# A change to a kernel

A Trainium2 kernel in raw Bass. Each change is traced through the code before it is run; then its result is given, and at the end why.

## The inputs

From the reference program:

~~~python
D_MODEL = 1024
BATCH = 1
SEQ = 512
DEPTH = 1
N_HEADS = 8
N_KV_HEADS = 2
HEAD_DIM = 64
GQA_GROUP = N_HEADS // N_KV_HEADS
ATTN_DIM = N_HEADS * HEAD_DIM
KV_DIM = N_KV_HEADS * HEAD_DIM
WINDOW = 128
ATTN_BLOCK = 128
ROT_DIM = HEAD_DIM // 4
ROPE_THETA = 500000.0
CONV_DIM = D_MODEL // 2
CONV_WIDTH = 3
SPLIT_SIZES = (ATTN_DIM, KV_DIM, KV_DIM, CONV_DIM, CONV_DIM, CONV_DIM, D_MODEL, D_MODEL)
PROJ_WIDTH = sum(SPLIT_SIZES)
SPLIT_POINTS = tuple(int(v) for v in np.cumsum(SPLIT_SIZES)[:-1])
N_GROUPS = 4
EXPERTS_PER_GROUP = 8
N_EXPERTS = N_GROUPS * EXPERTS_PER_GROUP
TOP_K = 2
D_FF_EXPERT = D_MODEL // 4
MOE_BLOCK = 128
NORM_EPS = 1e-6
MASK_VALUE = -1e30
DEPTH_2 = 2
ROPE_DIM = HEAD_DIM // 4
Q_BLOCK = 128
D_FF = 4 * D_MODEL
A_HEADS = 8
A_NOPE = HEAD_DIM - ROPE_DIM
A_KV_RANK = 256
IDX_HEADS = 8
IDX_DIM = 64
TOPK_MAX = 256
B_HEADS = 8
C_HEADS = 16
C_KV_GROUPS = 2
C_HPG = C_HEADS // C_KV_GROUPS
CMP_LEN = 32
CMP_STRIDE = 16
CMP_HIDDEN = 2 * HEAD_DIM
def setup_inputs(seed=0):
    out = dict(first_inputs(seed))
    for name, value in second_inputs(seed + 1).items():
        if name != "x":
            out[name + "_2"] = value
    return out
def setup_inputs(seed=0):
    import zlib
    import numpy as np
    out = dict(_drawn_inputs(seed))
    spreads = {}
    factors = {'q_norm_g': 6.533,
     'k_norm_g': 6.849,
     'attn_sink': 8.0,
     'b_router_group': 7.468,
     'b_router_expert': 4.617,
     'attn_norm_2': 3.842,
     'a_kv_norm_2': 8.0,
     'a_kidx_norm_2': 6.146,
     'c_b_gate_2': 18.426,
     'c_pe_k_2': 134.875,
     'c_pe_v_2': 188.552,
     'final_norm_2': 22.824,
     'mlp_norm_2': 4.717}
    for name, (base, spread) in spreads.items():
        noise = np.random.default_rng([zlib.crc32(name.encode()), seed]).standard_normal(out[name].shape)
        drawn = base * np.exp(spread * noise) if base else spread * noise
        out[name] = __import__('jax').numpy.asarray(drawn.astype(out[name].dtype))
    for name, factor in factors.items():
        out[name] = (out[name] * factor).astype(out[name].dtype)
    return out
~~~

## The kernel

This version passes the check below. Parts that the changes do not touch are left out, as marked.

~~~python
import concourse.bass as bass
from concourse import mybir
from concourse.alu_op_type import AluOpType as ALU
from contextlib import ExitStack
import numpy as np
F32 = mybir.dt.float32
F32R = mybir.dt.float32r
I32 = mybir.dt.int32
ACT = mybir.ActivationFunctionType
X = mybir.AxisListType.X
P = 128
T = 512
NT = T // P
D = 1024
KD = D // P
HD = 64
# ... lines 17 to 25 left out
NB = E + SPILL
TABW = 40
F = 4096
# ... lines 29 to 34 stand in the diff
SLOT = 4096
GELU_C = float((2 / np.pi) ** 0.5)
# ... lines 37 to 46 left out
CONVW, CONVB = 48, 60
# ... lines 48 to 86 left out
    for kind, e in order + [("down", EIGHTHS - 1)]:
# ... lines 88 to 92 left out
JOBS, WIDTH = {}, {}
_at = 0
for _n, _w in (("vec", 1),
# ... lines 96 to 98 left out
               ("norm2", KD), ("ai", NT), ("ax", NT), ("aq", NT), ("bv", NT), ("turn_small", 4), ("kh", 4), ("vh", NT),
# ... lines 100 to 106 stand in the diff
TAIL = {"wo": 1, "ao": 3, "mlp0": 4, "no": 5}
SPLIT_NORMS = (3, 4, 5)
# ... lines 109 to 125 left out
        for kind, e, first in MLP_STEPS:
# ... lines 127 to 142 left out
    last = b - (NB - 2)
# ... lines 144 to 148 left out
def weight_plan(w):
    plan = []
    def kview(a):
        return a.rearrange("(k p) n -> p k n", p=P)
    def cols(name, a, c0, c1, last=None):
        plan.append((name, [(0, KD * (c1 - c0), c1 - c0, 0, c1 - c0, kview(a)[:, :, c0:c1])], last))
    def whole(name, src, last=None):
        plan.append((name, [(0, SLOT, SLOT // src.shape[1], 0, SLOT // src.shape[1], src)], last))
    w_in = w["w_in"][0]
    for name, c0, c1, last in (("q", 0, 512, "q+3"), ("kv", 512, 768, "kv+3"), ("cc", 1280, 1792, "cc+3"),
                               ("cx", 1792, 2304, "cx+3"), ("cb", 768, 1280, "cb+3"),
                               ("ga0", 2304, 2816, "ga+3"), ("ga1", 2816, 3328, "ga+7"),
                               ("gc0", 3328, 3840, "gc+3"), ("gc1", 3840, 4352, "gc+7")):
# ... lines 162 to 179 left out
        for kind, e, _ in MLP_STEPS:
# ... lines 181 to 186 left out
    for name, c0, c1 in (("nk", 1024, 1536), ("nv", 1536, 1840), ("nq0", 0, 512), ("nq1", 512, 1024)):
# ... lines 188 to 194 stand in the diff
    return plan
def build(nc, w, out):
    ctx = ExitStack()
    with ctx:
# ... lines 199 to 206 left out
        def sem(name):
            return ctx.enter_context(nc.semaphore(name))
# ... lines 209 to 213 left out
        tok = sb("tok", [P, NT, D])
# ... lines 215 to 219 left out
        vec_rows = sb("vec_rows", [64, P])
        vec = sb("vec", [P, 64])
        pe_rows = sb("pe_rows", [32, P])
        stat = sb("stat", [P, 3, 256])
        small = sb("small", [P, 512])
# ... lines 225 to 230 left out
        def prm(name):
            return par[:, PAR[name][0]:PAR[name][1]]
# ... lines 233 to 258 left out
        moe_parts = (("logit", 144), ("w1", 512), ("w2", 512), ("w3", 512), ("oh1", 128), ("oh2", 128), ("asg", 128),
                    ("rank", 128), ("cnt", 32), ("spill", 32), ("incl", 32), ("obase", 32), ("s", 256), ("xg", 2048),
                    ("xT", 2048), ("sg", 512), ("hid", 512), ("hidT", 512), ("y", 2048), ("picked", NT * D))
        a2 = carve(moe_parts)
        a3 = carve((("bv", 2048), ("bqT", 2048), ("bkT", 2048), ("aqT", 2048), ("kiT", 512), ("krT", 512),
# ... lines 264 to 270 stand in the diff
        w_lo = [over(f"w_lo{i}", [P, 2048], "big", 8192 + 2048 * i) for i in range(2)]
        hid_hi = [over(f"hid_hi{i}", [P, UP_JOBS, T], *at) for i, at in enumerate((("tok", 0), ("big", 12288)))]
# ... lines 273 to 278 stand in the diff
        sumsq_ready = sem("sumsq_ready")
# ... lines 280 to 294 left out
        out_taken = [sem(f"out_taken{i}") for i in range(2)]
# ... lines 296 to 324 left out
        gelu_in = sem("gelu_in")
        gelu_sig = sem("gelu_sig")
        gelu_out = sem("gelu_out")
# ... lines 328 to 332 left out
        hidden_part = sem("hidden_part")
# ... lines 334 to 339 stand in the diff
        items = []
# ... lines 341 to 383 left out
        first_fox, first_nsa = n_band, n_band + 16 * NT
        qT2 = a4["qT"].rearrange("p (j n) -> p j n", j=8)
        kv2 = a4["kv"].rearrange("p (t n) -> p t n", t=NT)
# ... lines 387 to 401 stand in the diff
            for branch in range(2):
                for t in range(NT):
                    n = (t + 1) * P
                    items.append(dict(kind="pair", head=h, branch=branch, t=t, n=n, blocks=list(range(t + 1)), mask=cmask(t),
                                      gate=gate2[:, t, h * 3 + 1 + branch:h * 3 + 2 + branch],
# ... lines 407 to 412 stand in the diff
        yrow = small[:, 0:8].bitcast(I32)
        trow = small[:, 8:16].bitcast(I32)
# ... lines 415 to 422 left out
        negsink = small[:, 240:248]
# ... lines 424 to 442 left out
        def cpart(k):
            return a4["hid"][:, 128 * k:128 * k + 128]
        def rows(a):
            return a.rearrange("(k p) -> k p", p=P)
# ... lines 447 to 451 left out
        router_w3 = prm("router_w").rearrange("p (k n) -> p k n", k=KD)
        loads = [(const[:, :], w["constants"]),
# ... lines 454 to 460 stand in the diff
                 (prm("router_b")[:, G:G + E], everywhere(w["b_router_expert"][0])),
                 (prm("final"), everywhere(w["final_norm_2"])), (prm("sink"), everywhere(w["attn_sink"][0])),
                 (prm("forget_b"), everywhere(w["ab_b_forget_2"][0])),
                 (prm("ckv_gain"), everywhere(w["a_kv_norm_2"][0])),
                 (prm("kidx_gain"), everywhere(w["a_kidx_norm_2"][0])), (prm("gate_b"), everywhere(w["c_b_gate_2"][0])),
# ... lines 466 to 474 stand in the diff
        in_ring = [n for n in names if n != "experts"]
        slot_of = {n: i % RING for i, n in enumerate(in_ring)}
# ... lines 477 to 483 left out
        def slot(name):
            return ring[:, slot_of[name], :]
# ... lines 486 to 494 left out
        def product(eng, n, i=0):
            eng.wait_ge(proj_ready, i * 10 + (n + 1))
        def copied(eng, n, i=0):
            eng.wait_ge(proj_evacuated[n % 2], i * 5 + (n // 2 + 1))
        def copied_all(eng, name, count):
            for n in range(max(0, count - 2), count):
                copied(eng, JOBS[name] + n)
        def bank(n):
            return psA[n % 2]
# ... lines 504 to 515 left out
        def shifted(n, dst, copy, eng):
            product(eng, n)
            copy(dst[0:HD, :], bank(n)[0:HD, :])
            copy(dst[HD:P, 0:T - 1], bank(n)[HD:P, 1:T]).then_inc(proj_evacuated[n % 2], 1)
# ... lines 520 to 598 left out
        def _(pool):
# ... lines 600 to 653 left out
            for name in ("nk", "nv", "nq0", "nq1"):
# ... lines 655 to 661 stand in the diff
        @block.tensor
        def _(pe):
            def need(name):
                pe.wait_ge(w_arrived[slot_of[name]], arrived_at[name])
            def begin(n, i=0):
                if isinstance(i, int) and n // 2 + 5 * i <= 0:
                    return bank(n)
                pe.wait_ge(proj_evacuated[n % 2], i * 5 + n // 2)
                return bank(n)
            def turn(n, sources, i=0):
                o = begin(n, i)
                for c, a in enumerate(sources):
                    k = a.shape[0]
                    ins = pe.transpose(o[:, c * P:c * P + k], a, ident[0:k, 0:k])
                ins.then_inc(proj_ready, 1)
# ... lines 677 to 687 left out
            def feature_major(first, name, some=range(4)):
                need(name)
                s = slot(name)
                for m in some:
                    o = begin(first + m)
                    for k in range(KD):
                        ins = pe.matmul(o[:, :], s[:, k * 512 + m * P:k * 512 + (m + 1) * P], hT[:, k, :],
                                        start=(k == 0), stop=(k == KD - 1))
                    ins.then_inc(proj_ready, 1)
# ... lines 697 to 706 left out
            def normed_in(n):
                if n in SPLIT_NORMS:
                    pe.wait_ge(normed_lo, 2 * NT * (SPLIT_NORMS.index(n) + 1))
                    pe.wait_ge(normed_hi, 2 * NT * (SPLIT_NORMS.index(n) + 1))
                else:
                    for half in range(2):
# ... lines 713 to 731 stand in the diff
                                                stop=(c == len(it["scores"]) - 1))
# ... lines 733 to 742 left out
                    if first <= k < first + count:
                        it = items[k]
                        pe.wait_ge(turned_copied, k + 1)
                        if k >= 2:
                            pe.wait_ge(out_taken[k % 2], k // 2)
                        o, pt = psO[k % 2], PT[k % 2]
                        nb = len(it["blocks"])
# ... lines 750 to 756 stand in the diff
                                                start=(b == 0), stop=(b == nb - 1))
                        ins.then_inc(values_ready, 1)
            def attended(count):
                for k in (count - 2, count - 1):
                    pe.wait_ge(out_taken[k % 2], k // 2 + 1)
# ... lines 762 to 822 left out
            for c in range(2):
                feature_major(JOBS["ga"] + 4 * c, f"ga{c}")
            pe.wait_ge(heads_ready, 1)
# ... lines 826 to 833 stand in the diff
            for c in range(4):
                turn(JOBS["turn_o0"] + c, [tok[:, t, c * P:(c + 1) * P] for t in range(NT)])
# ... lines 836 to 839 left out
            for m in range(KD):
                for c, (name, src) in enumerate((("ap", attnT), ("cp", conv))):
# ... lines 842 to 846 left out
                    ins.then_inc(proj_ready, 1)
# ... lines 848 to 850 left out
# ... lines 851 to 856 stand in the diff
                    ins = pe.matmul(o[:, t * 36:(t + 1) * 36], hT[:, k, t * P:(t + 1) * P], router_w[:, k, :],
                                    start=(k == 0), stop=(k == KD - 1))
            ins.then_inc(proj_ready, 1)
# ... lines 860 to 941 left out
            for t in range(1, NT):
                for h in range(8):
                    n, r = JOBS["index"] + 8 * (t - 1) + h, 64 * (h % 2)
                    pe.matmul(begin(n)[:, 0:(t + 1) * P], qiT[r:r + 64, h // 2, t * P:(t + 1) * P],
                              kiT[r:r + 64, 0:(t + 1) * P], start=True, stop=True).then_inc(proj_ready, 1)
            feature_major(JOBS["bq"], "bq")
            for j in range(4):
# ... lines 949 to 957 stand in the diff
            mlp(0)
            split_token_major("nk", "nk", 0)
# ... lines 960 to 962 left out
            def turn_twice(n, sources):
                o = begin(n)
                for c, a in enumerate(sources):
                    k = a.shape[0]
                    for half in range(2):
                        ins = pe.matmul(o[HD * half:HD * (half + 1), c * P:c * P + k], a, ident[0:k, 0:k],
# ... lines 969 to 1011 stand in the diff
        def _(act):
            chain = [0]
            def link(ins):
                chain[0] += 1
                ins.then_inc(act_chain, 1)
                act.wait_ge(act_chain, chain[0])
            def A(o, i, f, **kw):
                return nc.scalar.activation(o, i, f, **kw)
            def evac(n, o, width=512, f=ACT.Copy, **kw):
                product(act, n)
                A(o, bank(n)[:, 0:width], f, **kw).then_inc(proj_evacuated[n % 2], 1)
# ... lines 1023 to 1043 left out
            def norm(n):
# ... lines 1045 to 1051 left out
                if n == 1:
                    act.wait_ge(normed, NT * 2)
# ... lines 1054 to 1061 stand in the diff
                        if k >= 2:
                            act.wait_ge(values_ready, k - 1)
                        n = P * len(items[k]["blocks"])
                        A(PT[k % 2][:, 0:n], psT[k % 2][:, 0:n], ACT.Copy).then_inc(turned_copied, 1)
                    if i < first + count:
                        it = items[i]
                        act.wait_ge(masked, i + 1)
                        if i >= 3:
                            act.wait_ge(turned, i - 2)
                            if items[i - 3]["kind"] == "cmp":
                                act.wait_ge(factor_ready, i - 2)
                        if it["kind"] == "cmp":
                            A(PR[i % 3][:, 0:256], S[i % 2][:, 0:256], ACT.Exp).then_inc(probs_ready, 1)
                        else:
                            if it["kind"] == "band":
                                A(esink[:, i:i + 1], prm("sink")[:, it["head"]:it["head"] + 1], ACT.Exp,
                                  bias=negm[:, i:i + 1])
                            A(PR[i % 3][:, 0:it["n"]], S[i % 2][:, 0:it["n"]], ACT.Exp, bias=negm[:, i:i + 1],
                              scale=-1.0, accum_out=sums[:, i:i + 1]).then_inc(probs_ready, 1)
# ... lines 1081 to 1102 left out
            def mlp(l):
                for kind, e, first in MLP_STEPS:
                    for half in range(2):
                        if kind == "up":
                            for f in range(2 * half, 2 * half + 2):
# ... lines 1108 to 1111 left out
                                A(S[f % 2], bank(n)[:, :], ACT.Relu).then_inc(proj_evacuated[n % 2], 1)
                                copied(act, n)
                                A(hid_hi[e % 2][:, f, :], S[f % 2], ACT.Square).then_inc(hidden_hi, 1)
                        elif e == EIGHTHS - 1 and half:
                            norm({0: 4, 1: 6}[l])
# ... lines 1117 to 1122 stand in the diff
            norm(0)
            for t in range(NT):
# ... lines 1125 to 1127 left out
                A(v1[:, t, :], bank(n)[:, P:2 * P], ACT.Copy).then_inc(proj_evacuated[n % 2], 1)
# ... lines 1129 to 1131 left out
            A(qss[:, 0:40], qss[:, 0:40], ACT.Sqrt).then_inc(head_root, 1)
            for m in range(KD):
# ... lines 1134 to 1142 stand in the diff
            norm(1)
            act.wait_ge(logits_shifted, 1)
            A(gexp, gexp, ACT.Exp).then_inc(logits_exp, 1)
            A(pexp, pexp, ACT.Exp).then_inc(logits_exp, 1)
            def hidden_out(p, i, ahead):
                n = moe_product(p, i, "hidden", ahead)
                product(act, n, i)
                A(ehidT[:, (p + ahead) % 2, :], bank(n)[:, 0:F_E], ACT.Copy).then_inc(proj_evacuated[n % 2], 1)
# ... lines 1151 to 1211 left out
            A(ncum[0:8, :], bank(n)[0:8, :], ACT.Copy).then_inc(proj_evacuated[n % 2], 1)
# ... lines 1213 to 1217 left out
            for m in range(4):
                evac(JOBS["bq"] + m, bqT[:, m, :], scale=SCALE)
# ... lines 1220 to 1227 stand in the diff
            mlp(0)
# ... lines 1229 to 1232 left out
            for half in range(2):
                for t in range(NT):
# ... lines 1235 to 1237 left out
                    else:
                        product(act, n)
                        A(kv2[:, t, 664:768], bank(n)[:, 0:104], ACT.Copy)
                        A(gate2[:, t, :], bank(n)[:, 104:152], ACT.Copy).then_inc(proj_evacuated[n % 2], 1)
                then_split(SPLIT_AT["nv"] + half)
            for c in range(2):
# ... lines 1244 to 1268 stand in the diff
        def _(dve):
            chain = [0]
            def link(ins):
                chain[0] += 1
                ins.then_inc(dve_chain, 1)
                dve.wait_ge(dve_chain, chain[0])
            def tt(o, a, b, op):
                return nc.vector.tensor_tensor(o, a, b, op)
            def ts(o, a, s1, s2=None, op0=ALU.mult, op1=None):
                if op1 is None:
                    return nc.vector.tensor_scalar(o, a, s1, None, op0)
                return nc.vector.tensor_scalar(o, a, s1, s2, op0, op1)
            def evac_to(n):
                product(dve, n)
                return bank(n)
# ... lines 1284 to 1342 left out
            def attention(first, count, meanwhile=None):
                for i in range(first, first + count + 3):
                    if i < first + count:
                        it = items[i]
                        dve.wait_ge(scores_ready, i + 1)
                        if i >= 2:
                            dve.wait_ge(probs_ready, i - 1)
                        if it["kind"] == "cmp":
                            s3 = S[i % 2][:, 0:256].rearrange("p (j n) -> p j n", j=8)
                            st = cmpst[:, it["index"], :]
                            link(tt(s3, psS[i % 2][:, 0:256].rearrange("p (j n) -> p j n", j=8),
                                    cmpmask[:, it["t"], :].unsqueeze(1).broadcast_to([P, 8, 32]), ALU.add))
                            link(nc.vector.tensor_reduce(st, s3, X, ALU.max))
                            tt(s3, s3, st.unsqueeze(2).broadcast_to([P, 8, 32]), ALU.subtract).then_inc(masked, 1)
                        else:
                            floor = negsink[:, it["head"]:it["head"] + 1] if it["kind"] == "band" else 3e38
                            nc.vector.tensor_tensor_reduce(
                                out=S[i % 2][:, 0:it["n"]], in0=psS[i % 2][:, 0:it["n"]], in1=it["mask"], scale=-1.0,
                                scalar=floor, op0=ALU.add, op1=ALU.min, accum_out=negm[:, i:i + 1]).then_inc(masked, 1)
                    k = i - 2
                    if first <= k < first + count:
                        factor(k)
                    k = i - 3
                    if first <= k < first + count:
                        finish(k)
                    k = i - 2
                    if first <= k < first + count and items[k]["kind"] == "pair":
                        gate_factor(k)
                    if meanwhile:
                        meanwhile(i - first)
            def factor(k):
                it, t = items[k], items[k]["t"]
# ... lines 1375 to 1386 stand in the diff
                else:
                    if it["kind"] == "band":
                        link(tt(total, total, esink[:, k:k + 1], ALU.add))
                    nc.vector.reciprocal(f, total).then_inc(factor_ready, 1)
            def gate_factor(k):
                f = fac[:, k:k + 1]
                dve.wait_ge(inverted, k - first_pair + 1)
                tt(f, f, items[k]["gate"], ALU.mult).then_inc(factor_ready, 1)
            def finish(k):
                it, t = items[k], items[k]["t"]
                f, o = fac[:, k:k + 1], psO[k % 2]
# ... lines 1398 to 1411 stand in the diff
                else:
                    ts(dst, o[:, 0:HD], f).then_inc(out_taken[k % 2], 1)
            def out_projection(n, name):
                for k in range(KD):
                    m = JOBS[f"turn_o{n}"] + k
                    dve.wait_ge(out_hi, (n - 1) * KD + k + 1)
                    tt(hT_lo[:, k, :], evac_to(m)[:, :], hT_hi[:, k, :].bitcast(F32), ALU.subtract).then_inc(out_lo, 1)
# ... lines 1419 to 1439 left out
                                add_to_x(f"mlp{l}", first + NT * half + t, t, 512 * half, 512 * (half + 1))
# ... lines 1441 to 1447 stand in the diff
                o = evac_to(n)
                nc.vector.tensor_copy(qk[:, t, 0:512].rearrange("p (j g d) -> p j g d", j=4, g=2),
                                      o[:, :].rearrange("p (g j d) -> p j g d", j=4, g=2))\
                    .then_inc(proj_evacuated[n % 2], 1)
# ... lines 1452 to 1456 left out
            for t in range(NT):
                last = tt(tok[:, t, 0:640], qk[:, t, :], qk[:, t, :], ALU.mult)
# ... lines 1459 to 1467 left out
            for m in range(4):
# ... lines 1469 to 1476 left out
                tt(conv[:, m, :], o[:, :], conv[:, m, :], ALU.mult).then_inc(proj_evacuated[n % 2], 1)
            dve.wait_ge(head_root, 1)
# ... lines 1479 to 1484 stand in the diff
            attention(0, n_band)
            for m in range(KD):
                for c, gate in enumerate((ga, gc)):
                    n = JOBS["merge"] + 2 * m + c
                    o = evac_to(n)
                    tt(gate[:, m, :], o[:, :], gate[:, m, :], ALU.mult).then_inc(proj_evacuated[n % 2], 1)
# ... lines 1491 to 1690 left out
            for c in range(4):
                for t in range(NT):
# ... lines 1693 to 1728 stand in the diff
        "w_out", "norm2_g", "w_router_group", "b_router_group", "w_router_expert", "b_router_expert", "w_gate_e",
# ... lines 1730 to 1732 left out
def kernel(**inputs):
# ... lines 1734 to 1744 left out
    w["constants"] = nc.dram_tensor("in_constants", (P, NCONST), _mybir.dt.float32, kind="ExternalInput").ap()
# ... lines 1746 to 1749 left out
~~~

## The check

Each version is built for the chip and then run in the instruction-level simulator with its race detector on. The run must end, and the outputs must be finite and agree with the reference within bounds. A version can fail by a data race, a semaphore race, a deadlock, NaN or inf, wrong values, a read of memory that it has not written, or a refusal by the build. The simulator fills memory that was never written with NaN and refuses most reads of bytes that still belong to an earlier tile.

## Change 1, to the kernel above

~~~diff
--- before.py
+++ after.py
@@ -29,6 +29,7 @@
 NF = F // P
 N_CMP = 31
 CMP_LEN, CMP_STRIDE = 32, 16
+CMP_TURN, CMP_FIRST, CMP_SECOND = 6, 16, 40
 KEEP = 128
 RING = 3
 BIG = 18900
@@ -100,7 +101,7 @@
                ("turn_qi", 4), ("forget", 1), ("index", 8 * (NT - 1)), ("bq", 4), ("turn_aq", 4), ("bk", 4),
                ("turn_o1", KD), ("ao", 3 * NT), ("tail3", NT + KD),
                ("mlp0", MLP_JOBS - NT), ("tail4", NT + KD),
-               ("nk", 2 * NT), ("nv", 2 * NT), ("nq", 4 * NT), ("turn_nk", 6), ("cmp", 3), ("turn_nq", 8), ("cmp2", 2),
+               ("nk", 2 * NT), ("nv", 2 * NT), ("nq", 4 * NT), ("turn_nk", 2), ("turn_nq", 8), ("cmp", 9),
                ("turn_o2", KD), ("no", 3 * NT), ("tail5", NT + KD), ("mlp1", MLP_JOBS)):
     JOBS[_n], WIDTH[_n] = _at, _w
     _at += _w
@@ -188,7 +189,7 @@
         cols(name, cw, c0, c1)
     for n, kind in enumerate("kv"):
         a = kview(w[f"c_cmp_{kind}_w1_2"][0])
-        plan.append((f"w1{kind}", [(0, CMP_LEN * HD, P, 0, P, a)], f"cmp+{n + 1}"))
+        plan.append((f"w1{kind}", [(0, CMP_LEN * HD, P, 0, P, a)], f"cmp+{n + 5}"))
     for c in range(2):
         cols(f"no{c}", w["c_w_out_2"][0], c * 512, c * 512 + 512)
     mlp(1)
@@ -264,7 +265,7 @@
                     ("ckvT", 1024), ("wb", 64), ("sel", 1152), ("kh", 2048), ("vh", 2048),
                     ("ncum", 512), ("sp", 96)))
         a4 = carve((("qT", 4096), ("kT2", 1024), ("win", 3072), ("weights", 4096), ("kv", 3072), ("gate", 192),
-                    ("kcT", 32), ("vcBD", 512), ("hid", 512), ("cmpst", 512)))
+                    ("kcBD", 64), ("vcBD", 256), ("hid", 512), ("cmpst", 64), ("cmpout", 512)))
         hT_hi = over("hT_hi", [P, KD, T], "hT", 0)
         hT_lo = over("hT_lo", [P, KD, T], "big", 0)
         w_hi = [over(f"w_hi{i}", [P, 2048], "big", 4096 + 2048 * i) for i in range(2)]
@@ -273,6 +274,7 @@
         hid_lo = [over(f"hid_lo{i}", [P, UP_JOBS, T], *at) for i, at in enumerate((("tok", 2048), ("big", 14336)))]
         x_loaded = [sem(f"x_loaded{i}") for i in range(NT)]
         const_loaded = sem("const_loaded")
+        params_loaded = sem("params_loaded")
         w_arrived = [sem(f"w_arrived{i}") for i in range(RING)]
         proj_ready = sem("proj_ready")
         proj_evacuated = [sem(f"proj_evacuated{i}") for i in range(2)]
@@ -334,6 +336,7 @@
         latent_zeroed = sem("latent_zeroed")
         latent_weights = sem("latent_weights")
         cmp_zeroed = sem("cmp_zeroed")
+        cmp_added = sem("cmp_added")
         dve_chain = sem("dve_chain")
         act_chain = sem("act_chain")
         block = ctx.enter_context(nc.Block())
@@ -387,15 +390,11 @@
         kT2 = a4["kT2"].rearrange("p (s n) -> p s n", s=2)
         win = a4["win"].rearrange("p (s g n) -> p s g n", s=2, g=3)
         gate2 = a4["gate"].rearrange("p (t n) -> p t n", t=NT)
-        kcT = a4["kcT"]
-        vcBD = a4["vcBD"].rearrange("p (g n) -> p g n", g=2)
+        kcBD, vcBD, cmpout = a4["kcBD"], a4["vcBD"], a4["cmpout"]
         chid = a4["hid"].rearrange("p (s n) -> p s n", s=8)
         cmpmask = cst("cmp").rearrange("p (t n) -> p t n", t=NT)
         cmpok = cst("cmpok")
         cmpst = a4["cmpst"].rearrange("p (i n) -> p i n", n=8)
-        for g in range(2):
-            for t in range(NT):
-                items.append(dict(kind="cmp", g=g, t=t, n=256, blocks=[0, 1], index=len(items) - first_nsa))
         first_pair = len(items)
         for h in range(16):
             g, j = h // 8, h % 8
@@ -407,6 +406,10 @@
                                       scores=[(qT2[64 * g:64 * g + 64, j, t * P:(t + 1) * P],
                                                kT2[64 * g:64 * g + 64, branch, 0:n])],
                                       values=kv2[:, :, 64 * g + (640 if branch else 384):64 * g + (704 if branch else 448)]))
+        first_cmp = len(items)
+        for c in range(2):
+            for t in range(NT):
+                items.append(dict(kind="cmp", c=c, t=t, n=256, blocks=[0, 1], index=len(items) - first_cmp))
         n_items = len(items)
         kiT, krT = a3["kiT"], a3["krT"]
         S, PR, PT = ([scr[:, i, :] for i in at] for at in ((0, 1), (2, 3, 4), (5, 6)))
@@ -454,7 +457,11 @@
                  (vec_rows[0:8, :], rows(w["norm1_g"][0])), (vec_rows[8:16, :], rows(w["norm2_g"][0])),
                  (vec_rows[16:24, :], rows(w["attn_norm_2"][0])), (vec_rows[24:32, :], rows(w["mlp_norm_2"][0])),
                  (vec_rows[32:40, :], rows(w["attn_norm_2"][1])), (vec_rows[40:48, :], rows(w["mlp_norm_2"][1])),
-                 (vec_rows[CONVB:CONVB + 4, :], rows(w["conv_b"][0])),
+                 (vec_rows[CONVB:CONVB + 4, :], rows(w["conv_b"][0]))]
+        for j in range(3):
+            loads.append((vec_rows[CONVW + 4 * j:CONVW + 4 * j + 4, :], rows(w["conv_w"][0][j])))
+        CONST_LOADS = len(loads)
+        later_loads = [
                  (pe_rows[:, 0:HD], w["c_pe_k_2"][0]), (pe_rows[:, HD:P], w["c_pe_v_2"][0]),
                  (qk_gain[:, 0:8, :], heads(w["q_norm_g"][0], 8)), (qk_gain[:, 8:10, :], heads(w["k_norm_g"][0], 2)),
                  (prm("router_b")[:, 0:G], everywhere(w["b_router_group"][0])),
@@ -466,9 +473,7 @@
                  (router_w3[:, :, 0:G], w["w_router_group"][0].rearrange("(k p) n -> p k n", p=P)),
                  (router_w3[:, :, G:G + E], w["w_router_expert"][0].rearrange("(k p) n -> p k n", p=P)),
                  (prm("cmp_w2")[:, 0:HD], w["c_cmp_k_w2_2"][0]), (prm("cmp_w2")[:, HD:2 * HD], w["c_cmp_v_w2_2"][0])]
-        for j in range(3):
-            loads.append((vec_rows[CONVW + 4 * j:CONVW + 4 * j + 4, :], rows(w["conv_w"][0][j])))
-        CONST_LOADS = len(loads)
+        PARAM_LOADS = len(later_loads)
         plan = weight_plan(w)
         names = [name for name, _, _ in plan]
         experts_at = names.index("experts")
@@ -655,7 +660,8 @@
                 for c in range(2):
                     then_split(SPLIT_AT[name] + c)
             product(pool, job("nq", WIDTH["nq"] - 1))
-            nc.gpsimd.memset(vcBD.rearrange("p g n -> p (g n)"), 0.0).then_inc(cmp_zeroed, 1)
+            nc.gpsimd.memset(vcBD, 0.0).then_inc(cmp_zeroed, 1)
+            nc.gpsimd.memset(kcBD, 0.0).then_inc(cmp_zeroed, 1)
             nc.gpsimd.memset(a4["hid"], 0.0).then_inc(cmp_zeroed, 1)
             nc.gpsimd.memset(win[:, :, 2, :], 0.0).then_inc(cmp_zeroed, 1)
             layer(1, "no")
@@ -713,19 +719,18 @@
                         copied(pe, norm_turn(n, NT - 1, half))
             def attention(first, count, meanwhile=None):
                 for i in range(first, first + count + 3):
-                    if i == first + 2 and meanwhile:
-                        meanwhile()
+                    if meanwhile:
+                        meanwhile(i - first)
                     if i < first + count:
                         it = items[i]
                         if i >= 2:
                             pe.wait_ge(masked, i - 1)
                         o = psS[i % 2]
                         if it["kind"] == "cmp":
-                            g = it["g"]
-                            for j in range(8):
-                                ins = pe.matmul(o[:, j * 32:(j + 1) * 32],
-                                                qT2[64 * g:64 * g + 64, j, it["t"] * P:(it["t"] + 1) * P],
-                                                kcT[64 * g:64 * g + 64, 0:32], start=True, stop=True)
+                            for j in range(4):
+                                ins = pe.matmul(o[:, j * 64:(j + 1) * 64],
+                                                qT2[:, 4 * it["c"] + j, it["t"] * P:(it["t"] + 1) * P], kcBD,
+                                                start=True, stop=True)
                         else:
                             for c, (a, b) in enumerate(it["scores"]):
                                 ins = pe.matmul(o[:, 0:it["n"]], a, b, start=(c == 0),
@@ -750,7 +755,7 @@
                         if it["kind"] == "cmp":
                             for b in range(2):
                                 ins = pe.matmul(o[:, b * 256:(b + 1) * 256], pt[:, b * P:(b + 1) * P],
-                                                vcBD[:, it["g"], :], start=True, stop=True)
+                                                vcBD, start=True, stop=True)
                         else:
                             for b, kb in enumerate(it["blocks"]):
                                 ins = pe.matmul(o[:, 0:HD], pt[:, b * P:(b + 1) * P], it["values"][:, kb, :],
@@ -826,8 +831,8 @@
             for j in range(5):
                 turn(JOBS["turn_q"] + j, [qk[:, t, j * P:(j + 1) * P] for t in range(NT)])
             copied_all(pe, "turn_q", 5)
-            def conv_gates():
-                for c in range(2):
+            def conv_gates(step):
+                for c in range(2 if step == 2 else 0):
                     feature_major(JOBS["gc"] + 4 * c, f"gc{c}")
             attention(0, n_band, conv_gates)
             attended(n_band)
@@ -851,6 +856,7 @@
             normed_in(1)
             n = JOBS["logits"]
             o = begin(n)
+            pe.wait_ge(params_loaded, PARAM_LOADS * 16)
             router_w = prm("router_w").rearrange("p (k n) -> p k n", k=KD)
             for t in range(NT):
                 for k in range(KD):
@@ -949,9 +955,10 @@
                 turn(JOBS["turn_aq"] + j, [tok[:, t, j * P:(j + 1) * P] for t in range(NT)])
             feature_major(JOBS["bk"], "bk", range(1))
             copied(pe, JOBS["bk"])
-            def further_keys():
-                feature_major(JOBS["bk"], "bk", range(1, 4))
-                copied_all(pe, "bk", 4)
+            def further_keys(step):
+                if step == 2:
+                    feature_major(JOBS["bk"], "bk", range(1, 4))
+                    copied_all(pe, "bk", 4)
             attention(first_fox, first_nsa - first_fox, further_keys)
             attended(first_nsa)
             out_projection(1, "ao")
@@ -969,43 +976,50 @@
                                         start=True, stop=True)
                 ins.then_inc(proj_ready, 1)
             pe.wait_ge(heads_ready, 3)
-            for c in range(4):
-                s, g = c // 2, c % 2
-                turn_twice(JOBS["turn_nk"] + c, [kv2[:, t, P * s + HD * g:P * s + HD * (g + 1)] for t in range(NT)])
             for c, col in enumerate((256, 512)):
-                turn(JOBS["turn_nk"] + 4 + c, [kv2[:, t, col:col + P] for t in range(NT)])
-            turn_twice(JOBS["cmp"], [pe_rows[:, HD * s:HD * (s + 1)] for s in range(2)])
-            copied_all(pe, "turn_nk", 6)
-            copied(pe, JOBS["cmp"])
-            for s, kind in enumerate("kv"):
-                need("w1" + kind)
-                w1 = slot("w1" + kind)
-                o = begin(JOBS["cmp"] + 1 + s)
-                for j in range(CMP_LEN // 2):
-                    ins = pe.matmul(o[:, 0:3 * N_CMP], w1[:, j * P:(j + 1) * P],
-                                    win[:, s, :, 2 * j:2 * j + CMP_STRIDE * (N_CMP - 1) + 1:CMP_STRIDE],
-                                    start=(j == 0), stop=(j == CMP_LEN // 2 - 1))
-                ins.then_inc(proj_ready, 1)
+                turn(JOBS["turn_nk"] + c, [kv2[:, t, col:col + P] for t in range(NT)])
             pe.wait_ge(heads_ready, 4)
             for j in range(8):
                 turn(JOBS["turn_nq"] + j, [tok[:, t, j * P:(j + 1) * P] for t in range(NT)])
-            pe.wait_ge(gelu_out, 1)
-            cmp_w2 = prm("cmp_w2").rearrange("p (s n) -> p s n", s=2)
-            o = begin(JOBS["cmp2"])
-            for g in range(2):
-                ins = pe.matmul(o[64 * g:64 * g + 64, 0:32], cmp_w2[:, 0, :], chid[:, 6, 32 * g:32 * g + 32],
-                                start=True, stop=True)
-            ins.then_inc(proj_ready, 1)
-            o = begin(JOBS["cmp2"] + 1)
-            for j in range(4):
-                for g in range(2):
-                    ins = pe.matmul(o[32 * j:32 * j + 32, 64 * g:64 * g + 64], chid[:, 7, 32 * g:32 * g + 32],
-                                    cmp_w2[:, 1, :], start=True, stop=True)
-            ins.then_inc(proj_ready, 1)
-            for c in range(2):
-                copied(pe, JOBS["cmp2"] + c)
-            attention(first_nsa, n_items - first_nsa)
+            copied_all(pe, "turn_nk", 2)
+            copied_all(pe, "turn_nq", 8)
+            def compress(step):
+                if step == CMP_TURN:
+                    for c in range(4):
+                        s, g = c // 2, c % 2
+                        turn_twice(JOBS["cmp"] + c, [kv2[:, t, P * s + HD * g:P * s + HD * (g + 1)] for t in range(NT)])
+                    pe.wait_ge(params_loaded, PARAM_LOADS * 16)
+                    turn_twice(JOBS["cmp"] + 4, [pe_rows[:, HD * s:HD * (s + 1)] for s in range(2)])
+                elif step == CMP_FIRST:
+                    copied_all(pe, "cmp", 5)
+                    for s, kind in enumerate("kv"):
+                        need("w1" + kind)
+                        w1 = slot("w1" + kind)
+                        o = begin(JOBS["cmp"] + 5 + s)
+                        for j in range(CMP_LEN // 2):
+                            ins = pe.matmul(o[:, 0:3 * N_CMP], w1[:, j * P:(j + 1) * P],
+                                            win[:, s, :, 2 * j:2 * j + CMP_STRIDE * (N_CMP - 1) + 1:CMP_STRIDE],
+                                            start=(j == 0), stop=(j == CMP_LEN // 2 - 1))
+                        ins.then_inc(proj_ready, 1)
+                elif step == CMP_SECOND:
+                    pe.wait_ge(gelu_out, 1)
+                    cmp_w2 = prm("cmp_w2").rearrange("p (s n) -> p s n", s=2)
+                    o = begin(JOBS["cmp"] + 7)
+                    for g in range(2):
+                        ins = pe.matmul(o[64 * g:64 * g + 64, 0:32], cmp_w2[:, 0, :], chid[:, 6, 32 * g:32 * g + 32],
+                                        start=True, stop=True)
+                    ins.then_inc(proj_ready, 1)
+                    o = begin(JOBS["cmp"] + 8)
+                    for j in range(4):
+                        for g in range(2):
+                            ins = pe.matmul(o[32 * j:32 * j + 32, 64 * g:64 * g + 64], chid[:, 7, 32 * g:32 * g + 32],
+                                            cmp_w2[:, 1, :], start=True, stop=True)
+                    ins.then_inc(proj_ready, 1)
+                elif step == first_cmp - first_nsa:
+                    copied_all(pe, "cmp", 9)
+            attention(first_nsa, n_items - first_nsa, compress)
             attended(n_items)
+            pe.wait_ge(cmp_added, 2 * NT)
             out_projection(2, "no")
             mlp(1)
         @block.scalar
@@ -1054,8 +1068,8 @@
                     act.dma_start(rows_dram.rearrange("(t p) d -> p t d", p=P), tok[:, :, :]).then_inc(rows_stored, 16)
             def attention(first, count, meanwhile=None):
                 for i in range(first, first + count + 2):
-                    if i == first + 2 and meanwhile:
-                        meanwhile()
+                    if meanwhile:
+                        meanwhile(i - first)
                     k = i - 2
                     if first <= k < first + count:
                         act.wait_ge(turned, k + 1)
@@ -1117,6 +1131,8 @@
                         then_split(SPLIT_AT[f"{kind}{l}{e}"] + half)
             for dst, src in loads:
                 act.dma_start(dst, src).then_inc(const_loaded, 16)
+            for dst, src in later_loads:
+                act.dma_start(dst, src).then_inc(params_loaded, 16)
             act.wait_ge(const_loaded, CONST_LOADS * 16)
             evac(JOBS["vec"], vec[:, :], 64)
             copied(act, JOBS["vec"])
@@ -1134,9 +1150,10 @@
                 evac(JOBS["ga"] + m, ga[:, m, :], f=ACT.Sigmoid)
             for j in range(5):
                 evac(JOBS["turn_q"] + j, qT1[:, j, :] if j < 4 else kT1)
-            def conv_gates():
-                for m in range(KD):
+            def conv_gates(step):
+                for m in range(KD if step == 2 else 0):
                     evac(JOBS["gc"] + m, gc[:, m, :], f=ACT.Sigmoid)
+            act.wait_ge(params_loaded, PARAM_LOADS * 16)
             attention(0, n_band, conv_gates)
             for c in range(4):
                 evac(JOBS["turn_o0"] + c, attnT[:, c, :])
@@ -1220,8 +1237,8 @@
             for j in range(4):
                 evac(JOBS["turn_aq"] + j, aqT[:, j, :])
             evac(JOBS["bk"], bkT[:, 0, :])
-            def further_keys():
-                for m in range(1, 4):
+            def further_keys(step):
+                for m in range(1, 4) if step == 2 else ():
                     evac(JOBS["bk"] + m, bkT[:, m, :])
             attention(first_fox, first_nsa - first_fox, further_keys)
             out_projection(1, "ao")
@@ -1244,25 +1261,31 @@
                 then_split(SPLIT_AT["nq0"] + c)
             act.wait_ge(gate_ready, 1)
             A(a4["gate"], a4["gate"], ACT.Sigmoid).then_inc(gate_ready, 1)
-            for g in range(2):
-                shifted(JOBS["turn_nk"] + g, win[:, 0, g, :], lambda o, i: A(o, i, ACT.Copy), act)
             for c in range(2):
-                evac(JOBS["turn_nk"] + 4 + c, kT2[:, c, :])
-            n = JOBS["cmp"]
-            product(act, n)
-            act.wait_ge(cmp_zeroed, 3)
-            for s in range(2):
-                A(win[0:HD, s, 2, 0:CMP_LEN], bank(n)[0:HD, s * P:s * P + CMP_LEN], ACT.Copy)
-                ins = A(win[HD:P, s, 2, 0:CMP_LEN - 1], bank(n)[HD:P, s * P + 1:s * P + CMP_LEN], ACT.Copy)
-            ins.then_inc(proj_evacuated[n % 2], 1)
-            for j in range(4):
+                evac(JOBS["turn_nk"] + c, kT2[:, c, :])
+            for j in range(8):
                 evac(JOBS["turn_nq"] + j, qT2[:, j, :])
-            act.wait_ge(gelu_in, 1)
-            A(cpart(2), cpart(1), ACT.Sigmoid, scale=2 * GELU_C).then_inc(gelu_sig, 1)
-            for j in range(4, 8):
-                evac(JOBS["turn_nq"] + j, qT2[:, j, :])
-            evac(JOBS["cmp2"], kcT, 32)
-            attention(first_nsa, n_items - first_nsa)
+            def compress(step):
+                if step == CMP_TURN:
+                    for g in range(2):
+                        shifted(JOBS["cmp"] + g, win[:, 0, g, :], lambda o, i: A(o, i, ACT.Copy), act)
+                elif step == CMP_TURN + 2:
+                    n = JOBS["cmp"] + 4
+                    product(act, n)
+                    act.wait_ge(cmp_zeroed, 4)
+                    for s in range(2):
+                        A(win[0:HD, s, 2, 0:CMP_LEN], bank(n)[0:HD, s * P:s * P + CMP_LEN], ACT.Copy)
+                        ins = A(win[HD:P, s, 2, 0:CMP_LEN - 1], bank(n)[HD:P, s * P + 1:s * P + CMP_LEN], ACT.Copy)
+                    ins.then_inc(proj_evacuated[n % 2], 1)
+                elif step == CMP_FIRST + 6:
+                    act.wait_ge(gelu_in, 1)
+                    A(cpart(2), cpart(1), ACT.Sigmoid, scale=2 * GELU_C).then_inc(gelu_sig, 1)
+                elif step == CMP_SECOND + 2:
+                    n = JOBS["cmp"] + 7
+                    product(act, n)
+                    A(kcBD[0:HD, 0:32], bank(n)[0:HD, 0:32], ACT.Copy)
+                    A(kcBD[HD:P, 32:64], bank(n)[HD:P, 0:32], ACT.Copy).then_inc(proj_evacuated[n % 2], 1)
+            attention(first_nsa, n_items - first_nsa, compress)
             out_projection(2, "no")
             mlp(1)
         @block.vector
@@ -1375,12 +1398,13 @@
                 f, total = fac[:, k:k + 1], sums[:, k:k + 1]
                 dve.wait_ge(probs_ready, k + 1)
                 if it["kind"] == "cmp":
-                    st, g = cmpst[:, it["index"], :], it["g"]
+                    st = cmpst[:, it["index"], :]
                     link(nc.vector.tensor_reduce(st, PR[k % 3][:, 0:256].rearrange("p (j n) -> p j n", j=8), X, ALU.add))
                     link(nc.vector.reciprocal(st, st))
                     nc.vector.scalar_tensor_tensor(
-                        out=st, in0=st, scalar=cmpok[:, t:t + 1],
-                        in1=gate2[:, t, g * 24:g * 24 + 24].rearrange("p (j r) -> p j r", r=3)[:, :, 0],
+                        out=st.rearrange("p (j g) -> p j g", g=2), in0=st.rearrange("p (j g) -> p j g", g=2),
+                        scalar=cmpok[:, t:t + 1],
+                        in1=gate2[:, t, :].rearrange("p (g j r) -> p j g r", g=2, r=3)[:, 4 * it["c"]:4 * it["c"] + 4, :, 0],
                         op0=ALU.mult, op1=ALU.mult).then_inc(factor_ready, 1)
                 elif it["kind"] == "pair":
                     nc.vector.reciprocal(f, total).then_inc(inverted, 1)
@@ -1398,14 +1422,18 @@
                 dve.wait_ge(values_ready, k + 1)
                 dve.wait_ge(factor_ready, k + 1)
                 if it["kind"] == "cmp":
-                    st, g = cmpst[:, it["index"], :], it["g"]
-                    tt(tok[:, t, g * 512:(g + 1) * 512].rearrange("p (j d) -> p j d", d=HD),
-                       o[:, :].rearrange("p (j d) -> p j d", d=HD), st.unsqueeze(2).broadcast_to([P, 8, HD]),
-                       ALU.mult).then_inc(out_taken[k % 2], 1)
+                    st = cmpst[:, it["index"], :]
+                    tt(cmpout.rearrange("p (j d) -> p j d", d=HD), o[:, :].rearrange("p (j d) -> p j d", d=HD),
+                       st.unsqueeze(2).broadcast_to([P, 8, HD]), ALU.mult).then_inc(out_taken[k % 2], 1)
+                    before_k = first_cmp - NT + t
+                    dve.wait_ge(out_taken[before_k % 2], before_k // 2 + 1)
+                    dve.wait_ge(out_taken[k % 2], k // 2 + 1)
+                    dst = tok[:, t, :].rearrange("p (g j d) -> p j g d", g=2, d=HD)[:, 4 * it["c"]:4 * it["c"] + 4, :, :]
+                    tt(dst, dst, cmpout.rearrange("p (j g d) -> p j g d", j=4, g=2), ALU.add).then_inc(cmp_added, 1)
                     return
                 dst = tok[:, t, it["head"] * HD:(it["head"] + 1) * HD]
-                if it["kind"] == "pair":
-                    before_k = k - NT if it["branch"] else first_nsa + (it["head"] // 8) * NT + t
+                if it["kind"] == "pair" and it["branch"]:
+                    before_k = k - NT
                     dve.wait_ge(out_taken[before_k % 2], before_k // 2 + 1)
                     nc.vector.scalar_tensor_tensor(out=dst, in0=o[:, 0:HD], scalar=f, in1=dst, op0=ALU.mult,
                                                    op1=ALU.add).then_inc(out_taken[k % 2], 1)
@@ -1441,7 +1469,6 @@
             nc.vector.memset(u[:, :, 0:T + 2:T + 1], 0.0)
             dve.wait_ge(const_loaded, CONST_LOADS * 16)
             copied(dve, JOBS["vec"])
-            link(ts(negsink, prm("sink"), -1.0))
             norm(0)
             for t in range(NT):
                 n = JOBS["q"] + t
@@ -1479,6 +1506,8 @@
             link(nc.vector.reciprocal(qss[:, 0:40], qss[:, 0:40]))
             link(ts(qss3[:, :, 0:8], qss3[:, :, 0:8], SCALE))
             link(tt(qk4, qk4, qss[:, 0:40].unsqueeze(2).broadcast_to([P, 40, HD]), ALU.mult))
+            dve.wait_ge(params_loaded, PARAM_LOADS * 16)
+            link(ts(negsink, prm("sink"), -1.0))
             link(tt(qk, qk, prm("qk_gain").unsqueeze(1).broadcast_to([P, NT, 640]), ALU.mult))
             rope(qk.rearrange("p t (h d) -> p t h d", d=HD), 10, scr.rearrange("p a n -> p (a n)"),
                  heads_ready)
@@ -1693,36 +1722,41 @@
                     n = JOBS["nq"] + NT * c + t
                     ts(tok[:, t, :].rearrange("p (j g d) -> p j g d", g=2, d=HD)[:, 4 * (c % 2):4 * (c % 2) + 4, c // 2, :],
                        evac_to(n)[:, 0:256].rearrange("p (j d) -> p j d", d=HD), SCALE).then_inc(proj_evacuated[n % 2], 1)
-            for g in range(2):
-                shifted(JOBS["turn_nk"] + 2 + g, win[:, 1, g, :], nc.vector.tensor_copy, dve)
             copied_all(dve, "nq", 4 * NT)
             dve.wait_ge(heads_ready, 3)
             rope(tok.rearrange("p t (h d) -> p t h d", d=HD), 16, temps, heads_ready)
-            dve.wait_ge(cmp_zeroed, 3)
-            for s in range(2):
-                n = JOBS["cmp"] + 1 + s
-                o = evac_to(n)
-                nc.vector.tensor_copy(small[:, 304 + s:305 + s], o[:, 2 * N_CMP:2 * N_CMP + 1])
-                nc.vector.tensor_copy(chid[:, s, :].rearrange("p (g n) -> p g n", g=2)[:, :, 0:N_CMP],
-                                      o[:, 0:2 * N_CMP].rearrange("p (g n) -> p g n", g=2))\
-                    .then_inc(proj_evacuated[n % 2], 1)
-            copied_all(dve, "cmp", 3)
-            for s in range(2):
-                windows = chid[:, s, :].rearrange("p (g n) -> p g n", g=2)[:, :, 0:N_CMP]
-                link(ts(windows, windows, small[:, 304 + s:305 + s], None, ALU.add))
-            link(tt(cpart(1), cpart(0), cpart(0), ALU.mult))
-            link(ts(cpart(1), cpart(1), 0.044715, 1.0, ALU.mult, ALU.add))
-            tt(cpart(1), cpart(1), cpart(0), ALU.mult).then_inc(gelu_in, 1)
-            dve.wait_ge(gelu_sig, 1)
-            tt(cpart(3), cpart(2), cpart(0), ALU.mult).then_inc(gelu_out, 1)
-            n = JOBS["cmp2"] + 1
-            o = evac_to(n)
-            for j in range(4):
-                last = nc.vector.tensor_copy(vcBD[32 * j:32 * j + 32, :, HD * j:HD * j + HD],
-                                             o[32 * j:32 * j + 32, 0:P].rearrange("p (g d) -> p g d", g=2))
-            last.then_inc(proj_evacuated[n % 2], 1)
+            def compress(step):
+                if step == CMP_TURN:
+                    for g in range(2):
+                        shifted(JOBS["cmp"] + 2 + g, win[:, 1, g, :], nc.vector.tensor_copy, dve)
+                elif step == CMP_FIRST + 3:
+                    dve.wait_ge(cmp_zeroed, 4)
+                    for s in range(2):
+                        n = JOBS["cmp"] + 5 + s
+                        o = evac_to(n)
+                        nc.vector.tensor_copy(small[:, 304 + s:305 + s], o[:, 2 * N_CMP:2 * N_CMP + 1])
+                        nc.vector.tensor_copy(chid[:, s, :].rearrange("p (g n) -> p g n", g=2)[:, :, 0:N_CMP],
+                                              o[:, 0:2 * N_CMP].rearrange("p (g n) -> p g n", g=2))\
+                            .then_inc(proj_evacuated[n % 2], 1)
+                    copied_all(dve, "cmp", 7)
+                    for s in range(2):
+                        windows = chid[:, s, :].rearrange("p (g n) -> p g n", g=2)[:, :, 0:N_CMP]
+                        link(ts(windows, windows, small[:, 304 + s:305 + s], None, ALU.add))
+                    link(tt(cpart(1), cpart(0), cpart(0), ALU.mult))
+                    link(ts(cpart(1), cpart(1), 0.044715, 1.0, ALU.mult, ALU.add))
+                    tt(cpart(1), cpart(1), cpart(0), ALU.mult).then_inc(gelu_in, 1)
+                elif step == CMP_FIRST + 9:
+                    dve.wait_ge(gelu_sig, 1)
+                    tt(cpart(3), cpart(2), cpart(0), ALU.mult).then_inc(gelu_out, 1)
+                elif step == CMP_SECOND + 2:
+                    n = JOBS["cmp"] + 8
+                    o = evac_to(n)
+                    for q in range(4):
+                        last = nc.vector.tensor_copy(vcBD[32 * q:32 * q + 32, HD * q:HD * q + HD],
+                                                     o[32 * q:32 * q + 32, HD * (q % 2):HD * (q % 2) + HD])
+                    last.then_inc(proj_evacuated[n % 2], 1)
             dve.wait_ge(gate_ready, 2)
-            attention(first_nsa, n_items - first_nsa)
+            attention(first_nsa, n_items - first_nsa, compress)
             out_projection(2, "no")
             mlp(1)
 _INS = ["x", "norm1_g", "w_in", "q_norm_g", "k_norm_g", "attn_sink", "conv_w", "conv_b", "w_attn_proj", "w_conv_proj",
~~~

### Trace

1. Hunks in order.
 - Constants: adds `CMP_TURN, CMP_FIRST, CMP_SECOND = 6, 16, 40`.
 - `JOBS`: `turn_nk` 6→2, `cmp` 3→9, `cmp2` dropped, and `turn_nq` placed before `cmp`.
 - Plan: `w1k`/`w1v` release labels become `cmp+5`/`cmp+6`.
 - `carve` of a4: `kcT`→`kcBD` 64, `vcBD` 512→256, `cmpst` 512→64, new `cmpout` 512.
 - Semaphores: new `params_loaded` and `cmp_added`.
 - Items: eight cmp items move after the pair items and are keyed by `c`.
 - Loads: split into `loads` and `later_loads`.
 - Pool: zeroes `kcBD`, so `cmp_zeroed` reaches 4.
 - PE: `attention` calls `meanwhile(i - first)` at each step start; cmp matmuls use `kcBD`; the router waits on `params_loaded`; compression moves into `compress(step)`.
 - ACT: same hook at the step start, with `compress` for its share.
 - DVE: cmp factor and finish rewritten, pair branch 0 writes directly, `negsink` moved, and compression goes into `compress`, passed to its `attention`.

2. Job numbers. The old widths were 6+3+8+2 = 19 and the new ones are 2+8+9 = 19, so `turn_o2` keeps its number and bank parity. Let C = `JOBS["cmp"]`. The uses are C..C+3 for the turns, C+4 for positions, C+5 and C+6 for the first layer, C+7 and C+8 for the second. That is nine jobs, each with one printed `proj_ready` increment.

3. Space. The old a4 total is 4096+1024+3072+4096+3072+192+32+512+512+512 = 17120 words. The new total is 4096+1024+3072+4096+3072+192+64+256+512+64+512 = 16960, so it shrinks. The first-layer scratch `hid` remains. Space closes.

4. Loads. Is anything from `later_loads` read before arrival? `vec_rows` 0..47, 48..59 and 60..63 are all in `loads`, and the vec evacuation still follows `const_loaded, CONST_LOADS * 16`. `negsink` and `qk_gain` follow `dve.wait_ge(params_loaded, PARAM_LOADS * 16)`. ACT's read of `prm("sink")` follows its own wait, and so do PE's router read and its `pe_rows` read. Both semaphores are awaited at their full totals, which the Trainium skill (DMA page) requires for landed data. Readers in left-out lines cannot be judged. The printed ones close.

5. Cmp layout. Score columns are j*64 + g*32 + n. `kcBD[0:HD, 0:32]` and `kcBD[HD:P, 32:64]` put group g on rows 64g, and the other two blocks are the Pool's zeros, so contracting all 128 rows separates the groups. The softmax view has eight rows numbered 2j+g. One 128-row block b carries q = 0..3 with g = q%2. The copy `vcBD[32 * q:32 * q + 32, HD * q:HD * q + HD]` from column `HD * (q % 2)` matches, giving output columns 64q within 256b. The factor view `(g j r) -> p j g r` and destination `(g j d) -> p j g d` use the same (j, g) order. Operands have equal shapes [P,4,2] and [P,4,2,64]. The layout closes.

6. Cmp accumulation. For t in c=0, `before_k = first_cmp - NT + t` is head 15, branch 1, the last writer of that token tile. DVE waits for its `out_taken`, then for the multiplication's own, then adds. `cmp_added` ends at 8 = 2*NT, the value PE awaits before the out projection. Closes.

7. Hook on the other attentions. `conv_gates(2)` on PE issues `gc` jobs, and ACT evacuates them in its own `conv_gates(2)`, run at its step start before any wait of step 2. `further_keys` has the same form. The evacuation waits in them need only ACT, whose hook precedes its step waits. Both equal the former `i == first + 2` point, so they close.

8. `compress` at step 6 on PE, F = `first_nsa`, so i = F+6. The loop body begins
 `if meanwhile: meanwhile(i - first)`
 and only afterwards issues scores for item F+6. Inside, C..C+3 are turned and then `turn_twice(JOBS["cmp"] + 4, ...)`. Each starts with `o = begin(n)`, that is
 `pe.wait_ge(proj_evacuated[n % 2], i * 5 + n // 2)`, with i defaulting to 0. The value n//2 counts every earlier job of that parity, through n-2.
 - C and C+1 need evacuations of C-2 and C-1, the last two `turn_nq` jobs. `copied_all(pe, "turn_nq", 8)` has passed.
 - C+2 and C+3 need C and C+1, evacuated by ACT's `shifted(JOBS["cmp"] + g, ...)` in ACT `compress(6)`.
 - C+4 needs C+2, evacuated by DVE's `shifted(JOBS["cmp"] + 2 + g, ...)` for g = 0.

9. Can ACT arrive? ACT's hook also stands before its step waits. To leave step 5 it needs `masked` for item F+5 and the transpose of item F+3. DVE can mask F+5, since PE issued those scores at its step 5. The PE transpose step is in left-out lines, so its exact place is not visible. If ACT arrives, C and C+1 are drained and PE reaches C+4; if it does not, PE is stuck sooner at C+2.

10. Can DVE reach its `compress(6)`? The DVE loop is printed whole, and its hook is the last statement:
 `if meanwhile: meanwhile(i - first)`.
 At i = F+6 its first action is
 `dve.wait_ge(scores_ready, i + 1)`, that is at least F+7. DVE's hook at step 5 runs `compress(5)`, which matches no branch, so C+2 is not drained there. The code between the rope and `attention(first_nsa, ...)` no longer drains it either: the old `shifted(JOBS["turn_nk"] + 2 + g, ...)` was removed from that place.

11. Is F+7 reachable on `scores_ready`? The increment is in a left-out line after the score matmuls. The numbering (item i awaited as i+1) and PE's issue point put item F+6 after `meanwhile(6)`. PE has issued scores for F..F+5 only, so the count is F+6. Could PE pass the wait and issue those scores anyway? The wait stands before them in PE's own instruction stream, and the TensorE page lets only LDWEIGHTS be pulled ahead, with MATMULs staying in program order. The cycle is then:
 - PE: `begin(C+4)` waits for C+2 to be evacuated, ahead of the scores of F+6.
 - DVE: waits for the scores of F+6, ahead of evacuating C+2.

12. Could another evacuation raise the same-parity count to (C+4)//2? Among jobs from C to C+4, that parity holds C, C+2 and C+4. C gives one, C+2 is stuck, and C+4 is not written. ACT moves to its step-6 body and waits on `masked` for F+6, which DVE cannot give. Pool has only memsets printed here, plus later layer work. Nothing breaks the cycle.

13. Remaining steps, briefly. At step 16 the wait `copied_all(pe, "cmp", 5)` needs C+3 from DVE step 6 and C+4 from ACT step 8, both earlier steps. C+5 and C+6 are evacuated at DVE step 19, and C+7 at PE step 40 finds them drained. C+7 and C+8 are drained at step 42, long before the cmp items at step 128 (16*2*4), where PE waits `copied_all(pe, "cmp", 9)`. Those distances leave room. Only C+4, issued in the same step as C+2 with DVE's hook at the step end, has none.

14. Weighing. Layouts, space and visible load waits close. The one fault is the PE–DVE cycle at step 6 of the last attention. It rests on program order and not on timing, so every schedule meets it. It comes before any new cmp score or accumulation runs. The forecast is that the kernel stops with PE waiting on `proj_evacuated` and DVE on `scores_ready`.

Verdict before the run: it deadlocks (chance of passing: 5 in 100).

### Result

The version deadlocked.

~~~text
DeadlockException: Deadlock detected!
simulate(): machine quiescent with 27 timeline(s) still parked — deadlock:
  Core 0: PE waits for ACT, ACT waits for PE.
  The program has branches, so an instruction said to be still to come may never run.
  Core 0: PE is stuck at I-6644 (Matmult, kernel.py:975): proj_evacuated0 (Sem110) is 270 and must be >= 271. ACT I-11979 (Activation, kernel.py:1033) would add 1, but comes 12 instructions after I-11963, where ACT is stuck; 67 more instructions would add to it.
  Core 0: ACT is stuck at I-11963 (EventSemaphore, just before kernel.py:1033): turned (Sem123) is 100 and must be >= 101. PE I-6652 (Matmult, kernel.py:745) would add 1, but comes 6 instructions after I-6644, where PE
~~~

## Trying a fix

Steps 8 to 12 found it. PE at line 975 is `turn_twice(JOBS["cmp"] + 4, ...)`: the missing increment, 271, is DVE's for C+2. ACT's `turned` 101 is item F+4 (F = 96); its I-11979 likely evacuates C+4 itself. PE must issue scores F+6 before C+4.

~~~diff
--- before.py
+++ after.py
@@ -989,4 +989,5 @@
                         s, g = c // 2, c % 2
                         turn_twice(JOBS["cmp"] + c, [kv2[:, t, P * s + HD * g:P * s + HD * (g + 1)] for t in range(NT)])
+                elif step == CMP_TURN + 1:
                     pe.wait_ge(params_loaded, PARAM_LOADS * 16)
                     turn_twice(JOBS["cmp"] + 4, [pe_rows[:, HD * s:HD * (s + 1)] for s in range(2)])
~~~

PE now issues the scores of F+6 before it waits for C+2, so DVE finishes step 6 and drains C+2 and C+3. PE turns C+4 at step 7, and ACT reads it at step 8. Job order and counts stay the same, and steps 16, 40 and 128 wait only on earlier steps. What the deadlock hid remains a risk: `win` is now used during attention, while left-out weight splits may write `w_hi` over it. A pass is still likelier. Chance of passing: 80 in 100.

The patched version failed with a data race.

~~~text
RaceCondition: Single-core race (core 0)
WRITE(big_53) without proper synchronization with prior op READ(big_53) which is DVE instruction #1906, but this WRITE is only synchronized with DVE instructions through #1905.
Prior Instruction I-16799 : DVE TensorTensor wait:S[out_taken0]>=116 out=[dt.float32@tok_51_set+2304:[[4096, 128], [64, 4], [512, 2], [1, 64]]] in=[dt.float32@tok_51_set+2304:[[4096, 128], [64, 4], [512, 2], [1, 64]], dt.float32@big_53_set+16448:[[18900, 128], [1, 512]]] op=AluOpType.add  update:S[cmp_added]++1
Current Instruction I-16802 : DVE TensorTensor wait:S[factor_ready]>=232 out=[dt.float32@big_53_set+16448:[[18900, 128], [1, 512]]] in=[dt.float32@psO1_set:[[512, 128], [1, 512]], dt.float32@big_53_set+16440:[[18900, 128], [1, 8], [0, 64]]] op=AluOpType.mult  update:S[out_taken1]++1
~~~

### A second try, on top of the first

The first fault is gone: the run now reaches the last cmp items, where a fault that the deadlock hid shows. I-16799 is the add in `finish`, reading `cmpout` (`big` at 16448). I-16802, waiting `factor_ready` 232, is the multiplication of item 231, index 7, which rewrites `cmpout` for every item. DVE is known synchronized only through #1905, one short of that add. For earlier cmp items `factor(k + 1)` runs between the two calls of `finish`, and its `link` waits order the older add. At the end item 232 does not exist, so no link stands between them. Change 1 set this off with one shared `cmpout` and an add nobody on DVE awaits. The repair must make each multiplication wait for all earlier adds, whose count on `cmp_added` is `it["index"]`.

~~~diff
--- before.py
+++ after.py
@@ -1425,4 +1425,6 @@
                 if it["kind"] == "cmp":
                     st = cmpst[:, it["index"], :]
+                    if it["index"]:
+                        dve.wait_ge(cmp_added, it["index"])
                     tt(cmpout.rearrange("p (j d) -> p j d", d=HD), o[:, :].rearrange("p (j d) -> p j d", d=HD),
                        st.unsqueeze(2).broadcast_to([P, 8, HD]), ALU.mult).then_inc(out_taken[k % 2], 1)
~~~

Item index i waits for i increments of `cmp_added`, exactly those of the adds already issued by DVE, so `cmpout` is free and no cycle arises. The next increment is ordered after the wait, and PE still sees 8 = 2*NT. No buffer grows. The run had already reached the last cmp item, so what remains is the out projection, the later MLP and the comparison of values, whose cmp layout the trace closed in step 5. Chance of passing: 88 in 100.

The patched version passed the check.

The run confirms both edits together; the patched version was not run on a chip. The patch cures both faults. C+4 is turned one step later. ACT's hook could instead have drained C+2 and C+3. "must make each multiplication wait" is too strong: `link` already ordered indices 1 to 6, and only index 7 needed the wait. The first try's "F = 96" leaned on left-out lines; the second message bears it out.

## Why change 1 failed

The rule comes from the code: each engine's stream meets its waits in program order, so a drain that follows a wait cannot free the producer blocked ahead of that wait's increment. The old kernel drained those jobs before `attention`. A chip would hang too. The second rule: a rewrite of shared scratch must be ordered after its last read. Before change 1 the cmp product went straight to `tok`, with no `cmpout`.

The trace in hindsight. The forecast was right. Steps 8, 10 and 11 decide it, by the true cause.

Step 12 is false: ACT "waits on `masked` for F+6". It first meets `act.wait_ge(turned, k + 1)`, for F+4.

Step 10 misplaces the removed `shifted(JOBS["turn_nk"] + 2 + g, ...)`: it stood before the rope, not between the rope and `attention`. The drain ahead of `attention` is gone all the same.

Step 6 is false where it "Closes". It checks the adds against `tok` and against PE's wait, but not the next multiplication against the last read of `cmpout`. The wait on the item's own `out_taken` comes after that multiplication. The run of the first try shows this race, and the patched version closes it.

Step 14's "The one fault" falls with it.

Step 9's open doubt about ACT's arrival is settled: ACT passed its hook. Steps 9 and 11 leaned on left-out lines, and the result bears them out.

To carry over. When jobs move into per-step hooks of an attention loop, compare where each engine calls the hook relative to that step's waits: a drain hooked at the end of a step cannot serve a producer that blocks at the start of the same step, if the draining engine first waits in that step for what the producer issues after the block. For a newly shared scratch buffer, also check that the next write waits for the last read, above all at the last items, where waits that came from later items are missing.
